# A change to a kernel

A Trainium2 kernel in raw Bass. Each change is traced through the code before it is run; then its result is given, and at the end why.

## The inputs

From the reference program:

~~~python
D_MODEL = 1024
BATCH = 1
SEQ = 512
DEPTH = 2
N_MIXERS = 2
HEAD_DIM = 64
V_DIM = 2 * HEAD_DIM
N_HEADS = D_MODEL // V_DIM
QK_WIDTH = N_HEADS * 2 * HEAD_DIM
V_WIDTH = N_HEADS * V_DIM
ROT_DIM = HEAD_DIM // 4
ROPE_THETA = 500000.0
Q_BLOCK = 128
CONV_WIDTH = 3
CONV_DIM = D_MODEL
D_FF = 4 * D_MODEL
EPS = 1e-6
N_ATTN = (DEPTH + 1) // 2
N_CONV = DEPTH // 2
N_A_LAYERS = DEPTH // 2
N_B_LAYERS = DEPTH - N_A_LAYERS
DN_ALPHA = (2 * DEPTH) ** 0.25
DN_BETA = (8 * DEPTH) ** -0.25
SSD_EXPAND = 2
SSD_D_INNER = SSD_EXPAND * D_MODEL
SSD_HEAD_DIM = 64
SSD_N_HEADS = SSD_D_INNER // SSD_HEAD_DIM
SSD_N_GROUPS = 8
SSD_HEADS_PER_GROUP = SSD_N_HEADS // SSD_N_GROUPS
SSD_D_STATE = 128
SSD_CONV = 4
SSD_CHUNK = 128
SSD_GN = SSD_N_GROUPS * SSD_D_STATE
SSD_CONV_DIM = SSD_D_INNER + 2 * SSD_GN
SSD_IN_DIM = 2 * SSD_D_INNER + 2 * SSD_GN + SSD_N_HEADS
SSD_DT_MIN = 0.001
SSD_DT_MAX = 0.1
MLA_N_HEADS = D_MODEL // 128
MLA_Q_RANK = 384
MLA_KV_RANK = 256
MLA_NOPE = 128
def setup_inputs(seed=0):
    out = dict(first_inputs(seed))
    for name, value in second_inputs(seed + 1).items():
        if name != "x":
            out[name + "_2"] = value
    return out
def setup_inputs(seed=0):
    import zlib
    import numpy as np
    out = dict(_drawn_inputs(seed))
    spreads = {}
    factors = {'attn_lambda_q2': 8.0,
     'norm_mlp_post': 3.092,
     'ssd_conv_b_2': 8.0,
     'ssd_D_2': 8.0,
     'ssd_norm_g_2': 8.0,
     'kv_norm_g_2': 8.0,
     'kv_up_k_2': 3.083,
     'q_down_proj_2': 2.676,
     'q_norm_g_2': 8.0,
     'q_up_proj_2': 2.731,
     'ffn_conv_b_2': 6.678}
    for name, (base, spread) in spreads.items():
        noise = np.random.default_rng([zlib.crc32(name.encode()), seed]).standard_normal(out[name].shape)
        drawn = base * np.exp(spread * noise) if base else spread * noise
        out[name] = __import__('jax').numpy.asarray(drawn.astype(out[name].dtype))
    for name, factor in factors.items():
        out[name] = (out[name] * factor).astype(out[name].dtype)
    return out
~~~

## The kernel

This version passes the check below. Parts that the changes do not touch are left out, as marked.

~~~python
import math
from contextlib import ExitStack, contextmanager
import numpy as np
import concourse.bass as bass
from concourse import mybir
F32 = mybir.dt.float32
F32R = mybir.dt.float32r
I32 = mybir.dt.int32
ACT = mybir.ActivationFunctionType
ALU = mybir.AluOpType
AX_X = mybir.AxisListType.X
P = 128
T = 512
TB = T // P
D = 1024
DT_ = D // P
# ... lines 17 to 23 left out
HALF_ROT = 8
# ... lines 25 to 36 left out
FFN_T = FFN // P
FFN_HALVES = (10, 12)
MLA_NOPE, MLA_ROPE = 128, 64
# ... lines 40 to 62 left out
class Stage:
    def __init__(self, name, iters, slabs, ring):
        self.name, self.iters, self.slabs, self.ring = name, iters, slabs, ring
        self.first = None
# ... lines 67 to 71 left out
class Slab:
    def __init__(self, slot, k, width, source, use, freed):
        self.slot, self.k, self.width, self.source, self.use, self.freed = slot, k, width, source, use, freed
def loop(eng, n, start=0):
    return range(start, n)
SECTIONS = ("attention", "mlp 0", "conv", "mlp 1", "ssd", "ffn 0", "mla", "ffn 1")
def program(nc, a, out, sections=SECTIONS):
# ... lines 79 to 83 left out
    xT = sb("xT", [P, DT_, T])
    acc = sb("acc", [P, DT_, T])
# ... lines 86 to 101 left out
    tmp = sb("tmp", [P, 6, T])
# ... lines 103 to 106 left out
    ps = ctx.enter_context(nc.psum_tensor("ps", [P, 8, T], F32))
# ... lines 108 to 112 left out
    stat4, rstd4, half4 = sm[:, 0:4], sm[:, 4:8], sm[:, 8:12]
# ... lines 114 to 120 left out
    half_mean, shift_left, shift_sq = (ln[:, 4 * k:4 * k + 4] for k in range(3))
    def new(name):
        return ctx.enter_context(nc.semaphore(name))
    class s:
# ... lines 125 to 130 left out
        shifted = new("shifted")
        ln_small = new("ln_small")
        pre_sq = new("pre_sq")
        pre_sum = new("pre_sum")
        pre_stat = new("pre_stat")
# ... lines 136 to 140 left out
        cross_bc = new("cross_bc")
        acc_sq = new("acc_sq")
        half_sum = new("half_sum")
        factor_done = new("factor_done")
# ... lines 145 to 155 left out
        x_new = new("x_new")
# ... lines 157 to 270 left out
    def v(name, j=0):
        if isinstance(j, int):
            return vec[:, V[name] + j:V[name] + j + 1]
        return vec[:, bass.ds(j + V[name], 1)]
# ... lines 275 to 296 left out
    for section in sections:
# ... lines 298 to 307 left out
        elif section.startswith("mlp"):
            layer = int(section[-1])
# ... lines 310 to 313 left out
        elif section.startswith("ffn"):
            layer = int(section[-1])
# ... lines 316 to 379 left out
    def load_slabs(sp, first, end, behind=None):
# ... lines 381 to 391 left out
    class Split:
        def __init__(self):
            self.hi_next = self.lo_next = 0
# ... lines 395 to 452 left out
    def tally(name, n):
        tallies[name] = tallies.get(name, 0) + n
        return tallies[name] - n
    class Dense:
        def __init__(self, st, xh, xl, parts, ready, kind, gather=None, from_parts=False, tail=0):
            self.gather, self.from_parts, self.tail = gather, from_parts, tail
            self.shift = gather == "sums"
            self.st, self.xh, self.xl, self.parts, self.ready, self.kind = st, xh, xl, parts, ready, kind
            self.tiles = len(st.slabs) // parts
            self.ring = 4 if tail else min(self.tiles, 4)
            self.bank = 4 if parts > 1 or (self.tiles > 4 and not tail) else 0
            self.full = DT_ - tail
            self.before = acc_before[0]
            acc_before[0] += self.full
            if self.shift:
                self.f0, self.sh0 = next_tally("gathered"), tally("shifted", DT_)
                self.v0 = {x: tally(x, n) for x, n in (("cross_stat", 3), ("cross_var", 3), ("cross_bc", 5))}
                self.sum_bank = 3 if parts > 1 else 7
            self.g0 = tally("sq_sum", self.full + 1 + 2 * tail) if gather else 0
            self.sq0 = tally("acc_sq", self.full + 2 * tail) if gather else 0
# ... lines 473 to 509 left out
        def tensor(self, pe):
            st = self.st
            for n, i, t in self.order()[self.early:]:
# ... lines 513 to 515 left out
                for q in range(self.parts):
                    pos = t * self.parts + q
                    multiply(pe, st, pos, i, ps[:, self.bank_of(n), :], self.xh, self.xl, x0, first=q == 0,
                             last=q == self.parts - 1, ready=self.between(pe, n, x0), j0=self.rows.get(n, 0))
# ... lines 520 to 548 left out
        def shift_spread(self, pe):
# ... lines 550 to 553 left out
            end.then_inc(s.cross_bc, 1)
        def shift_mean(self, dve):
# ... lines 556 to 558 left out
            dve.wait_ge(s.cross_bc, self.v0["cross_bc"] + 1)
        def shifts(self):
            return (2, 3, 4, 5, 0, 1, 6, 7) if self.ahead else (2, 0, 1, 3, 4, 5, 6, 7)
        def shift_tile(self, dve, n):
            shift = ps[:, self.sum_bank, :]
# ... lines 564 to 568 left out
        def wait_shift(self, eng, n):
            eng.wait_ge(s.shifted, self.sh0 + self.shifts().index(n) + 1)
# ... lines 571 to 657 left out
        def evict(self, dve, n, po, cols=slice(0, T)):
# ... lines 659 to 666 left out
        def vector(self, dve):
# ... lines 668 to 672 left out
            for j, i, t in self.order():
# ... lines 674 to 683 left out
                if self.gather:
                    dve.wait_ge(s.acc_sq, j + (self.sq0 + 1))
                    src = tmp[:, 4 + j % 2, :]
                    dve.wait_ge(s.sq_sum, j + (SEED + self.g0 + 1))
                    dve.tensor_tensor(gather, gather, src, ALU.add).then_inc(s.sq_sum, 1)
# ... lines 689 to 692 left out
        def done(self, eng, j):
            eng.wait_ge(s.acc_done, SEED + self.before + j + 1)
    tiles_before = [0]
    hidden_before = [0]
    class Up:
        def __init__(self, st, h, norm):
            self.norm = norm
            self.st, self.h, self.tiles = st, h, 4
            self.before = tiles_before[0]
            tiles_before[0] += self.tiles * st.iters
            self.hid = hidden_before[0]
            hidden_before[0] += self.tiles * st.iters
            self.sq = squares_before[0]
            squares_before[0] += self.tiles * st.iters
# ... lines 707 to 718 left out
        def scalar(self, act):
            for i in loop(act, self.st.iters):
                for t in range(4):
# ... lines 722 to 728 left out
                    act.activation(tile(bh, 4 * i + t), tmp[:, 2 + t % 2, :], ACT.Copy).then_inc(s.hid_hi, 1)
        def vector(self, dve):
            for i in loop(dve, self.st.iters):
                for t in range(4):
# ... lines 733 to 736 left out
                    dve.tensor_tensor(tile(bl, 4 * i + t), tmp[:, 2 + t % 2, :],
                                      tile(bh, 4 * i + t).bitcast(F32), ALU.subtract).then_inc(s.hid_lo, 1)
# ... lines 739 to 749 left out
    def half_columns(half):
        return slice(half * T // 2, (half + 1) * T // 2)
    class Reduction:
# ... lines 753 to 755 left out
        def __init__(self, n, width, eps, bank, bank_in=7, squares=None):
            self.bank_in = bank_in
            self.n, self.scale, self.eps, self.bank = n, 1.0 / width, eps, bank
            self.r, self.s0, self.p = Reduction.count, Reduction.stats, Reduction.pows
            self.q0 = Reduction.sq
            Reduction.count += 1
            Reduction.stats += n
            Reduction.pows += 1
            Reduction.sq += squares or n
        sq = 0
        def square(self, act, j, src, to):
            act.wait_ge(s.stat_used, SEED + self.s0 + j - 1)
            act.activation(tmp[:, to, :], src, ACT.Square).then_inc(s.stat_in, 1)
        def stat(self, pe, j):
            pe.wait_ge(s.stat_in, self.q0 + j + 1)
            src = tmp[:, 4 + j % 2, :]
# ... lines 772 to 779 left out
        def gpsimd(self, pool):
            pool.wait_ge(s.var_done, self.r + 1)
            pool.tensor_tensor(rstd4, stat4, half4, ALU.pow).then_inc(s.rstd_done, 1)
        def ready(self, eng):
            eng.wait_ge(s.bc_done, self.r + 1)
    class Deferred:
        def __init__(self, gain, layer):
            self.gain, self.layer = gain, layer
            self.h = tally("h", 2 * DT_)
            self.p0, self.a0 = tally("pre_sq", DT_), tally("pre_sum", DT_)
            self.s0 = tally("pre_stat", 1)
            self.f = tally("factor", 2)
        def square(self, act, j):
            if j > 1:
                act.wait_ge(s.pre_sum, self.a0 + j - 1)
            act.activation(tmp[:, 4 + j % 2, :], xT[:, j, :], ACT.Square).then_inc(s.pre_sq, 1)
        def add_up(self, pool, j):
            pool.wait_ge(s.pre_sq, self.p0 + j + 1)
            if j == 0:
                pool.tensor_copy(gather, tmp[:, 4, :]).then_inc(s.pre_sum, 1)
            else:
                pool.wait_ge(s.pre_sum, self.a0 + j)
                pool.tensor_tensor(gather, gather, tmp[:, 4 + j % 2, :], ALU.add).then_inc(s.pre_sum, 1)
        def stat(self, pe):
            pe.wait_ge(s.pre_sum, self.a0 + DT_)
# ... lines 805 to 807 left out
            end.then_inc(s.pre_stat, 1)
        def vector(self, dve):
            dve.wait_ge(s.pre_stat, self.s0 + 1)
            dve.tensor_scalar(r_two, ps[:, 7, 0:4], 1.0 / D, EPS, ALU.mult, ALU.add).then_inc(s.factor_done, 1)
            dve.wait_ge(s.factor_done, self.f + 1)
            dve.scalar_tensor_tensor(r_four, r_two, EPS, r_two, ALU.mult, ALU.mult).then_inc(s.factor_done, 1)
        def wait_factor(self, eng):
            eng.wait_ge(s.factor_done, self.f + 2)
        def ready(self, pe, k):
            pe.wait_ge(s.h_lo, self.h + k + 1)
    class DeferredSpread:
        def __init__(self, gain, layer):
            self.gain, self.layer = gain, layer
            self.red = Reduction(DT_ + 1, D, EPS, 7, bank_in=5, squares=DT_)
            self.h = tally("h", 2 * DT_)
        def ready(self, pe, k):
            pe.wait_ge(s.h_lo, self.h + k + 1)
    class Plain:
        gain = None
        def __init__(self):
            self.h = tally("h", 2 * DT_)
        def ready(self, pe, k):
            pe.wait_ge(s.h_lo, self.h + k + 1)
    class PreNorm:
        BANK = 4
        def __init__(self, gain, layer):
            self.gain, self.layer = gain, layer
            self.h = tally("h", DT_)
            self.g0, self.sq0 = tally("sq_sum", DT_ + 1), tally("acc_sq", DT_)
            self.v0 = {x: tally(x, 1) for x in ("cross_stat", "cross_var", "cross_rstd", "cross_bc")}
        def g(self, j):
            return v(self.gain, self.layer * DT_ + j)
        def scalar(self, act):
            split.hi(act, 1)
            act.wait_ge(s.vec_in, 16)
            for j in range(DT_):
                x_loaded(act, j)
                act.activation(hh[:, j, :], xT[:, j, :], ACT.Copy, scale=self.g(j)).then_inc(s.h_hi, 1)
                if j % 4 == 3:
                    split.hi(act, 2 + j // 4)
            for j in range(DT_):
                act.wait_ge(s.sq_sum, SEED + self.g0 + j)
                act.activation(ps[:, j % 2, :], xT[:, j, :], ACT.Square).then_inc(s.acc_sq, 1)
# ... lines 851 to 854 left out
        def vector(self, dve):
# ... lines 856 to 858 left out
            for j in range(DT_):
                dve.wait_ge(s.h_hi, self.h + j + 1)
                dve.scalar_tensor_tensor(hl[:, j, :], xT[:, j, :], self.g(j), hh[:, j, :].bitcast(F32), ALU.mult,
                                         ALU.subtract).then_inc(s.h_lo, 1)
# ... lines 863 to 876 left out
        def spread(self, pe):
# ... lines 878 to 880 left out
            end.then_inc(s.cross_bc, 1)
        def tables(self, dve):
            dve.wait_ge(s.cross_bc, self.v0["cross_bc"] + 1)
# ... lines 884 to 888 left out
        def gpsimd(self, pool):
            split.lo(pool, 3)
            pool.wait_ge(s.cross_var, self.v0["cross_var"] + 1)
            pool.tensor_tensor(rstd4, stat4, half4, ALU.pow).then_inc(s.cross_rstd, 1)
        def ready(self, pe, k):
            pe.wait_ge(s.h_lo, self.h + k + 1)
    class Crossing:
        STAT, SPREAD = (5, 9)
        def __init__(self, gain, layer, dense, then):
            self.gain, self.layer, self.dense, self.then = gain, layer, dense, then
            self.next = None
            d = dense
            self.tail = list(range(DT_ - d.tail, DT_))
            self.split_at = d.st.end
            if d.parts > 1:
                self.bank = {(0, 7): 7, (1, 7): 4}
                self.scratch = 6
            else:
                self.bank = {(0, 6): 4, (0, 7): 5, (1, 6): 6, (1, 7): 7}
                self.scratch = 4
            n = 2 * d.tail
            self.m0, self.e0 = tally("tail_mm", d.tail), tally("tail_acc", n)
# ... lines 911 to 916 stand in the diff
            d = self.dense
            st, cols = d.st, half_columns(half)
            for n in self.tail:
                i, t = n // d.tiles, n % d.tiles
                po = ps[:, self.bank[half, n], cols]
                self.bank_free(pe, half, n)
                x0 = 0
                for q in range(d.parts):
# ... lines 925 to 927 left out
                    for j in range(slab.k):
                        w = slice(j * slab.width, (j + 1) * slab.width)
                        end = product(pe, po, wh[:, slab.slot, w], wl[:, slab.slot, w], d.xh[:, x0 + j, cols],
                                      d.xl[:, x0 + j, cols], x0 + j == 0, q == d.parts - 1 and j == slab.k - 1)
# ... lines 932 to 938 left out
        def bank_free(self, pe, half, n):
# ... lines 940 to 942 left out
            if d.shift and d.parts == 1 and not d.ahead:
# ... lines 944 to 946 left out
        def head_products(self, pe, half):
            parts = self.next.head(pe)
            cols = half_columns(half)
# ... lines 950 to 967 left out
        def tensor(self, pe):
# ... lines 969 to 978 left out
            if not self.next:
# ... lines 980 to 991 left out
        def tail_square(self, act, half, n):
            bank, cols, k = self.bank[half, n], half_columns(half), self.number(half, n)
            act.wait_ge(s.tail_acc, self.e0 + k + 1)
            act.activation(ps[:, bank, cols], acc[:, n, cols], ACT.Square).then_inc(s.acc_sq, 1)
        def scalar(self, act):
            split.hi(act, self.split_at + self.ahead())
            for n in self.tail:
# ... lines 999 to 1011 stand in the diff
        def ahead(self):
            return self.next.ahead if self.next else 0
        def tail_out(self, dve, half, n):
            d, k = self.dense, self.number(half, n)
            if half == 0:
# ... lines 1017 to 1019 left out
            cols = half_columns(half)
            d.evict(dve, n, ps[:, self.bank[half, n], cols], cols).then_inc(s.tail_acc, 1)
        def tail_sum(self, dve, half, n):
            k, cols = self.number(half, n), half_columns(half)
            dve.wait_ge(s.acc_sq, self.q0 + k + 1)
            dve.wait_ge(s.sq_sum, self.a0 + k)
            room = self.squares[:, cols]
            dve.tensor_tensor(room, room, ps[:, self.bank[half, n], cols], ALU.add).then_inc(s.sq_sum, 1)
        def vector(self, dve):
            for n in self.tail:
                self.tail_out(dve, 0, n)
                self.tail_sum(dve, 0, n)
            self.variance(dve, 0)
            for j in range(self.early_firsts):
                self.first(dve, 0, j)
# ... lines 1035 to 1041 stand in the diff
                        self.first_low(dve)
# ... lines 1043 to 1049 stand in the diff
                        self.tail_out(dve, 1, DT_ - 1)
                    if half == 0 and j == total:
                        self.tail_sum(dve, 1, DT_ - 1)
                    if half == 0 and j == factor:
                        self.variance(dve, 1)
        early_firsts = 0
        def spread_mean(self, pe, half):
            pass
        def power(self, pool, half):
            b = slice(2 * half, 2 * half + 2)
            pool.wait_ge(s.cross_var, self.v1 + half + 1)
            pool.tensor_tensor(rstd4[:, b], stat4[:, b], half4[:, b], ALU.pow).then_inc(s.cross_rstd, 1)
        def low(self, eng, half, j):
            cols = half_columns(half)
            eng.wait_ge(s.h_hi, self.then.h + half * DT_ + j + 1)
            eng.tensor_tensor(hl[:, j, cols], self.source(j)[:, cols], hh[:, j, cols].bitcast(F32),
                              ALU.subtract).then_inc(s.h_lo, 1)
        def gpsimd(self, pool):
            if self.dense.ahead:
                split.lo(pool, self.split_at + self.ahead() - 1)
                self.power(pool, 0)
                split.lo(pool, self.split_at + self.ahead())
            else:
# ... lines 1073 to 1079 stand in the diff
                self.low(pool, 0, j)
                if j == 3:
                    self.power(pool, 1)
            split.lo(pool, self.split_at + self.ahead() + 1)
            for j in range(DT_):
                self.low(pool, 1, j)
            split.lo(pool, self.split_at + self.ahead() + self.next.more)
        def done(self, eng, j, half=1):
            eng.wait_ge(s.x_new, self.x + half * DT_ + j + 1)
    class SquareCrossing(Crossing):
        squares = gather
        def __init__(self, gain, layer, dense, then, factor=None):
            super().__init__(gain, layer, dense, then())
            self.factor = factor
            self.s1, self.v1, self.b1 = tally("cross_stat", 2), tally("cross_var", 2), tally("cross_bc", 2)
            self.n = tally("norm", 2 * DT_)
# ... lines 1096 to 1102 left out
        def spread(self, pe, half):
            bank = self.bank[half, DT_ - 1]
            pe.wait_ge(s.cross_rstd, self.r0 + half + 1)
            for b in (2 * half, 2 * half + 1):
                end = pe.transpose(ps[:, bank, b * P:(b + 1) * P], rstd4[:, b:b + 1].to_broadcast([P, P]), ident)
            end.then_inc(s.cross_bc, 1)
        def source(self, j):
            return acc[:, j, :] if self.then.gain else xT[:, j, :]
        def high(self, act, half, j):
            cols = half_columns(half)
            act.wait_ge(s.x_new, self.x + half * DT_ + j + 1)
            if self.then.gain:
                g = v(self.then.gain, self.then.layer * DT_ + j)
                if half == 0 and j == 0:
                    act.activation(hh[:, j, cols], xT[:, j, cols], ACT.Copy, scale=g).then_inc(s.h_hi, 1)
                    return
                act.activation(hh[:, j, cols], xT[:, j, cols], ACT.Copy, scale=g)
                act.activation(acc[:, j, cols], xT[:, j, cols], ACT.Copy, scale=g).then_inc(s.h_hi, 1)
            else:
                act.activation(hh[:, j, cols], xT[:, j, cols], ACT.Copy).then_inc(s.h_hi, 1)
        def first_value(self, dve):
            pass
        def first_low(self, dve):
# ... lines 1126 to 1128 left out
            cols = half_columns(0)
            dve.wait_ge(s.h_hi, self.then.h + 1)
            dve.scalar_tensor_tensor(hl[:, 0, cols], xT[:, 0, cols], v(self.then.gain, self.then.layer * DT_),
                                     hh[:, 0, cols].bitcast(F32), ALU.mult, ALU.subtract).then_inc(s.h_lo, 1)
        def variance(self, dve, half):
# ... lines 1134 to 1136 left out
            if self.factor:
                self.factor.wait_factor(dve)
# ... lines 1139 to 1142 left out
        def first(self, dve, half, j):
            cols = half_columns(half)
            if j == 0:
                dve.wait_ge(s.cross_bc, self.b1 + half + 1)
            room = ps[:, self.scratch, 256 * (j % 2):256 * (j % 2) + 256]
            dve.scalar_tensor_tensor(room, acc[:, j, cols], v(self.gain, self.layer * DT_ + j),
                                     ps[:, self.bank[half, DT_ - 1], cols], ALU.mult, ALU.mult).then_inc(s.normed, 1)
        def second(self, dve, half, j):
            cols, k = half_columns(half), half * DT_ + j
            room = ps[:, self.scratch, 256 * (j % 2):256 * (j % 2) + 256]
            dve.wait_ge(s.normed, self.n + k + 1)
            dve.tensor_tensor(xT[:, j, cols], xT[:, j, cols], room, ALU.add).then_inc(s.x_new, 1)
    class LayerCrossing(Crossing):
        squares = gather2
        def __init__(self, gain, bias, layer, dense, last=False):
            super().__init__(gain, layer, dense, None if last else Plain())
            self.bias = bias
            self.s1, self.v1, self.b1 = (dense.v0[x] + 1 for x in ("cross_stat", "cross_var", "cross_bc"))
            self.n, self.c0 = tally("norm", 2 * DT_), tally("shifted", 2 * DT_)
            self.l0 = tally("ln_small", 4)
            self.f1 = dense.f0 + dense.summed()
            if dense.ahead:
# ... lines 1165 to 1170 stand in the diff
                pe.wait_ge(s.shifted, self.dense.sh0 + DT_)
        def stat(self, pe, half):
            n0 = half * T // 2
            parts = [(gather, 0)] + [(acc[:, n, :], 0) for n in range(self.dense.summed(), DT_)] + [(gather2, 2)]
            pe.wait_ge(s.gathered, self.f1)
            if half and self.dense.parts == 1:
                pe.wait_ge(s.sq_sum, self.a0 + self.number(1, DT_ - 2) + 1)
            for k, (src, to) in enumerate(parts):
                if k == 1:
                    pe.wait_ge(s.tail_acc, self.e0 + self.number(half, DT_ - 1) + 1)
                if src is gather2:
                    pe.wait_ge(s.sq_sum, self.a0 + self.number(half, DT_ - 1) + 1)
                for b in range(2):
                    c = n0 + b * P
                    end = pe.matmul(self.sums(half, to + b), src[:, c:c + P], ones[:, 0:1],
# ... lines 1186 to 1188 left out
        def spread_half(self, pe, half, src, to):
            for b in range(2):
                c = 2 * half + b
                end = pe.transpose(to[:, b * P:(b + 1) * P], src[:, c:c + 1].to_broadcast([P, P]), ident)
            return end
        def mean(self, half):
            bank = self.bank[half, DT_ - 1] if half else 5 if self.dense.parts > 1 else self.bank[0, DT_ - 2]
            return ps[:, bank, half_columns(1 - half)]
        def rstd(self, half):
            return ps[:, self.bank[half, DT_ - 1], half_columns(half)]
        def spread_mean(self, pe, half):
            pe.wait_ge(s.ln_small, self.l0 + 2 * half + 1)
            self.spread_half(pe, half, shift_left, self.mean(half)).then_inc(s.cross_bc, 1)
        def spread(self, pe, half):
            pe.wait_ge(s.cross_rstd, self.r0 + half + 1)
            self.spread_half(pe, half, rstd4, self.rstd(half)).then_inc(s.cross_bc, 1)
# ... lines 1205 to 1214 stand in the diff
                act.activation(hh[:, j, cols], acc[:, j, cols], ACT.Identity, bias=b, scale=g).then_inc(s.h_hi, 1)
                if k == 0:
                    return
            act.activation(xT[:, j, cols], acc[:, j, cols], ACT.Identity, bias=b, scale=g).then_inc(s.x_new, 1)
        def first_value(self, dve):
            cols = half_columns(0)
            g, b = v(self.gain, self.layer * DT_), v(self.bias, self.layer * DT_)
            dve.wait_ge(s.normed, self.n + 1)
            dve.tensor_scalar(xT[:, 0, cols], acc[:, 0, cols], g, b, ALU.mult, ALU.add).then_inc(s.x_new, 1)
        def first_low(self, dve):
            self.low(dve, 0, 0)
        def low(self, eng, half, j):
            self.done(eng, j, half)
            super().low(eng, half, j)
        def variance(self, dve, half):
            dve.wait_ge(s.cross_stat, self.s1 + half + 1)
            b = slice(2 * half, 2 * half + 2)
            dve.tensor_scalar(shift_left[:, b], self.sums(half, 0, 2), 1.0 / D, None, ALU.mult)\
                .then_inc(s.ln_small, 1)
            dve.wait_ge(s.ln_small, self.l0 + 2 * half + 1)
            dve.scalar_tensor_tensor(shift_sq[:, b], self.sums(half, 0, 2), 1.0 / D, shift_left[:, b], ALU.mult,
                                     ALU.mult).then_inc(s.ln_small, 1)
            dve.wait_ge(s.ln_small, self.l0 + 2 * half + 2)
            dve.scalar_tensor_tensor(stat4[:, b], self.sums(half, 2, 2), 1.0 / D, shift_sq[:, b], ALU.mult,
                                     ALU.subtract).then_inc(s.cross_var, 1)
        def first(self, dve, half, j):
            if j == 0:
                dve.wait_ge(s.cross_bc, self.b1 + (4 if half else 1))
# ... lines 1243 to 1249 stand in the diff
            dve.wait_ge(s.shifted, self.c0 + k + 1)
            dve.tensor_tensor(m, m, self.rstd(half), ALU.mult).then_inc(s.normed, 1)
    ORDER = (3, 2, 0, 1)
    SCORED = {3: (1, 2), 2: (5, 6), 0: (5, 6), 1: (8, 8)}
    MAXED = {3: 1, 2: 3, 0: 3, 1: 4}
    SCORE = {(c, 3): (c, 0) for c in range(2)} | {(c, 2): (2 + c, 0) for c in range(2)}
    SCORE |= {(c, 0): (2 + c, 384) for c in range(2)} | {(c, 1): (4, 256 * c) for c in range(2)}
    def score_place(h, c, b):
        return (6, 0) if (c, b) == (1, 1) and 0 < h < HEADS - 1 else SCORE[c, b]
    POFF = {0: 0, 1: 128, 2: 384, 3: 768}
    def attended(eng_transpose, src, done):
        for kt in (0, 1, 3, 2):
            bank, off = TRI[kt]
            for b in range(kt, TB):
                end = eng_transpose(ps[:, bank, off + (b - kt) * P:off + (b - kt + 1) * P],
                                    src[:, POFF[b] + kt * P:POFF[b] + (kt + 1) * P], ident)
            if kt != 1:
                end.then_inc(done, 1)
    class DiffAttention:
# ... lines 1269 to 1272 left out
        def __init__(self, st, h):
            self.st, self.h = st, h
# ... lines 1275 to 1328 left out
        def rotate(self, sp, h, c):
# ... lines 1330 to 1334 left out
            for base in (0, 64):
                for half in range(2):
                    to, src = (slice(base + x * HALF_ROT, base + (x + 1) * HALF_ROT) for x in (half, 1 - half))
                    sp.dma_start(tmp[to, 3 + c, :], tmp[src, c, :]).then_inc(s.rotated[c], 16)
# ... lines 1339 to 1349 left out
        def tensor(self, pe):
# ... lines 1351 to 1355 left out
            for c in range(3):
                multiply(pe, self.st, c, 0, ps[:, 5 + c, :], hh, hl, 0,
                         ready=(lambda j: self.h.ready(pe, j), None, norm)[c])
# ... lines 1359 to 1398 left out
        def exps(self, act, h):
            for n, b in enumerate(ORDER):
                act.wait_ge(s.negmax, 4 * h + MAXED[b])
                for c in range(2):
                    bank, off = score_place(h, c, b)
                    w = (b + 1) * P
                    act.activation(self.prob[c][:, POFF[b]:POFF[b] + w], ps[:, bank, off:off + w], ACT.Exp,
                                   bias=nm[:, 2 * n + c:2 * n + c + 1], scale=64 ** -0.5,
                                   accum_out=den[:, 2 * n + c:2 * n + c + 1]).then_inc(s.exp_done, 1)
        def raw(self, act, h, c, more=True):
            wait_product(act, self.st, c, h)
            act.activation(tmp[:, c, :], ps[:, 5 + c, :], ACT.Copy).then_inc(s.raw_done, 1)
            if more:
                hi_after(act, self.st, c, h)
        def probs_hi(self, act, h):
            for b in range(3):
                act.wait_ge(s.at_done, 3 * h + b + 1)
                act.activation(bh[:, self.A_ + b, 0:TRI_W[b]], ps[:, b, 0:TRI_W[b]], ACT.Copy).then_inc(s.at_hi, 1)
# ... lines 1417 to 1421 left out
        def qk_hi(self, act, h):
            act.wait_ge(s.rope_done, 6 * h + 3)
            act.activation(bh[:, self.Q_, :], tmp[:, 0, :], ACT.Copy).then_inc(s.qk_hi, 1)
            act.wait_ge(s.rope_done, 6 * h + 6)
            act.activation(bh[:, self.K_, :], tmp[:, 1, :], ACT.Copy).then_inc(s.qk_hi, 1)
        def v_hi(self, act, h):
            act.wait_ge(s.vt_done, h + 1)
            act.wait_ge(s.cross_rstd, 1)
            for b in range(TB):
                k = slice(b * P, (b + 1) * P)
                act.activation(bh[:, self.V_, k], ps[:, 7, k], ACT.Copy, scale=rstd4[:, b:b + 1]).then_inc(s.v_hi, 1)
        def out_hi(self, act, h):
            act.wait_ge(s.ot_done, h + 1)
            act.activation(tile(bh, h), ps[:, 7, :], ACT.Copy, scale=subg).then_inc(s.ot_hi, 1)
# ... lines 1436 to 1487 left out
        def probs_lo(self, dve, h):
            for b in range(3):
                dve.wait_ge(s.at_hi, 3 * h + b + 1)
                w = slice(0, TRI_W[b])
                dve.tensor_tensor(bl[:, self.A_ + b, w], ps[:, b, w], bh[:, self.A_ + b, w].bitcast(F32),
                                  ALU.subtract).then_inc(s.at_lo, 1)
# ... lines 1494 to 1508 left out
        def qk_lo(self, dve, h):
            dve.wait_ge(s.qk_hi, 2 * h + 1)
            dve.tensor_tensor(bl[:, self.Q_, :], tmp[:, 0, :], bh[:, self.Q_, :].bitcast(F32),
                              ALU.subtract).then_inc(s.qk_lo, 1)
            dve.wait_ge(s.qk_hi, 2 * h + 2)
            dve.tensor_tensor(bl[:, self.K_, :], tmp[:, 1, :], bh[:, self.K_, :].bitcast(F32),
                              ALU.subtract).then_inc(s.qk_lo, 1)
        def v_low(self, dve, h):
            dve.wait_ge(s.v_hi, TB * h + TB)
            for b in range(TB):
                k = slice(b * P, (b + 1) * P)
                dve.scalar_tensor_tensor(bl[:, self.V_, k], ps[:, 7, k], rstd4[:, b:b + 1],
                                         bh[:, self.V_, k].bitcast(F32), ALU.mult, ALU.subtract).then_inc(s.v_lo, 1)
        def out_lo(self, dve, h):
            dve.wait_ge(s.ot_hi, h + 1)
            dve.scalar_tensor_tensor(tile(bl, h), ps[:, 7, :], subg, tile(bh, h).bitcast(F32),
                                     ALU.mult, ALU.subtract).then_inc(s.ot_lo, 1)
# ... lines 1526 to 1559 left out
        def ready(self, pe, k):
            pe.wait_ge(s.ot_lo, SEED + k + 1)
    class ShortConv:
        r, r_squared = cb[:, 0, :], cb[:, 1, :]
        def __init__(self, st, h):
            self.st, self.h = st, h
            self.hid = hidden_before[0]
            hidden_before[0] += DT_
# ... lines 1568 to 1584 left out
        def scalar(self, act):
            for j in range(DT_):
                act.wait_ge(s.stat_used, SEED + self.h.red.s0 + j - 1)
                act.activation(ps[:, 6 + j % 2, :], xT[:, j, :], ACT.Square).then_inc(s.stat_in, 1)
            for i in loop(act, 4):
                for u in range(2):
                    if i == 0 and u == 0:
                        split.hi(act, self.st.at(2, 1))
                        self.h.red.ready(act)
                        act.activation(self.r, ps[:, 7, :], ACT.Copy).then_inc(s.conv_factor, 1)
                        act.activation(self.r_squared, ps[:, 7, :], ACT.Square).then_inc(s.conv_factor, 1)
                    act.wait_ge(s.conv_u, 2 * i + (SEED + u + 1))
                    act.activation(tmp[:, 3 * u + 2, :], tmp[:, 3 * u + 1, :], ACT.Copy,
                                   scale=v("conv_w", 16 + 2 * i + u)).then_inc(s.conv_scaled, 1)
                    hi_after(act, self.st, 3 * u + 1, i)
                    act.wait_ge(s.gated, 2 * i + (SEED + u + 1))
                    act.activation(tile(bh, 2 * i + u), tmp[:, 3 * u, :], ACT.Copy).then_inc(s.hid_hi, 1)
# ... lines 1602 to 1622 left out
        def vector(self, dve):
# ... lines 1624 to 1626 left out
            for i in loop(dve, 4):
                for u in range(2):
# ... lines 1629 to 1647 left out
                    dve.tensor_tensor(tile(bl, 2 * i + u), t0, tile(bh, 2 * i + u).bitcast(F32),
                                      ALU.subtract).then_inc(s.hid_lo, 1)
# ... lines 1650 to 1652 left out
    class GatedUp:
        def __init__(self, st, layer, tile0, h):
            self.fresh = tile0 == 0
            self.st, self.w0, self.b0, self.h = st, layer * 3 * 2 * FFN_T + tile0, layer * 2 * FFN_T + tile0, h
            self.before = tally("ffn_bank", 4 * st.iters)
            self.n = tally("ffn_tiles", 2 * st.iters)
            self.hid = hidden_before[0]
            hidden_before[0] += 2 * st.iters
# ... lines 1661 to 1674 left out
        def scalar(self, act):
            for i in loop(act, self.st.iters):
                for u in range(2):
                    act.wait_ge(s.hid_lo, 2 * i + (self.hid + u - 1))
                    for n in range(2):
                        wait_product(act, self.st, 2 * u + n, i)
                        act.activation(tmp[:, 3 * u + n, :], ps[:, 2 * u + n, :], ACT.Identity,
                                       bias=v("ffn_b", 2 * i + (self.b0 + n * FFN_T + u)),
                                       scale=self.taps(n, 2, i, u)).then_inc(s.ffn_scaled, 1)
                        hi_after(act, self.st, 2 * u + n, i)
                    act.wait_ge(s.conv_read, 4 * i + (SEED + self.before + 2 * u + 1))
                    act.activation(tmp[:, 3 * u + 2, :], tmp[:, 3 * u, :], ACT.Tanh, scale=0.5).then_inc(s.ffn_gate, 1)
# ... lines 1687 to 1709 left out
    class Latents:
# ... lines 1711 to 1713 left out
        scale = (MLA_NOPE + MLA_ROPE) ** -0.5
        q_scale = oss
        def __init__(self, st, h):
            self.st, self.h = st, h
            self.kv = Reduction(2, KV_RANK, EPS, 6)
            self.q = Reduction(3, Q_RANK, EPS, 6)
            self.v0 = {x: tally(x, 2) for x in ("cross_var", "cross_rstd")}
            self.b0 = tally("cross_bc", 1)
# ... lines 1722 to 1864 left out
    class LatentAttention:
# ... lines 1866 to 1871 left out
        scale = (MLA_NOPE + MLA_ROPE) ** -0.5
        def __init__(self, st, lat):
            self.st, self.lat = st, lat
# ... lines 1875 to 1981 left out
        def exps(self, act, h):
            for n, b in enumerate((3, 2, 0, 1)):
# ... lines 1984 to 1986 left out
                act.activation(self.prob[:, POFF[b]:POFF[b] + w], ps[:, bank, off:off + w], ACT.Exp,
                               bias=nm[:, n:n + 1], scale=Latents.q_scale[:, b:b + 1],
# ... lines 1989 to 2007 left out
        def value_views(self):
            for n, bank in enumerate(self.V_BANK):
                for e in range(2):
                    src = ps[:, bank, :].rearrange("p (b e c) -> p b e c", b=2, e=2)[:, :, e, :]
# ... lines 2012 to 2113 left out
        def ready(self, pe, k):
# ... lines 2115 to 2117 left out
    class StepSizes:
        def __init__(self, st, ssd):
            self.st, self.ssd = st, ssd
# ... lines 2121 to 2198 left out
    class Ssd:
# ... lines 2200 to 2206 left out
        def __init__(self, st, half, steps, before):
            self.before = before
            self.st, self.g0, self.i0, self.steps = st, GROUPS // 2 * half, half, steps
        def bank_of(self, i, pos):
            return (4, 6, 7)[pos - 3] if i + self.g0 == 0 and pos > 2 else pos % 3
        def project(self, pe, i, pos, ready=None):
# ... lines 2213 to 2329 left out
        def scaled(self, act, i, n):
# ... lines 2331 to 2338 left out
            act.activation(tmp[:, 1 + n, :], ps[:, self.bank_of(i, n), :], ACT.Identity, bias=self.conv_col(i, n, 4),
                           scale=self.conv_col(i, n, 3)).then_inc(s.sc_scaled, 1)
# ... lines 2341 to 2348 left out
        def bc_high(self, act, i, n):
# ... lines 2350 to 2352 left out
            act.activation(bh[:, self.B_ + n, :], tmp[:, 1 + n, :], ACT.Copy).then_inc(s.bc_hi, 1)
# ... lines 2354 to 2361 left out
        def x_copy(self, act, i):
            for c in range(2):
                act.wait_ge(s.x_nat, 2 * (i + self.g0) + c + 1)
                act.activation(self.x_turned[:, c, :], ps[:, 3 + c, :], ACT.Copy).then_inc(s.x_copied, 1)
        def head_exps(self, act, j, k):
# ... lines 2367 to 2369 left out
            for r in range(TB):
# ... lines 2371 to 2373 left out
                act.activation(e, e, ACT.Exp, bias=neg_cum[:, c:c + 1]).then_inc(s.e_done, 1)
        def y_copy(self, act, i, p):
# ... lines 2376 to 2378 left out
            act.activation(self.y[p], ps[:, 6, :], ACT.Copy).then_inc(s.y_copied, 1)
# ... lines 2380 to 2389 left out
        def y_high(self, act, i):
            for p in range(2):
                act.wait_ge(s.y_norm, 2 * (i + self.g0) + p + 1)
                act.activation(tile(bh, 2 * i + p), self.y[p], ACT.Copy).then_inc(s.y_hi, 1)
# ... lines 2394 to 2462 left out
        def mask_sums(self, eng, j, pair):
            eng.wait_ge(s.decay_in[pair], 32 * (j + 1))
            for k in (2 * pair, 2 * pair + 1):
                flat = self.decay[k].rearrange("p a t -> p (a t)")
                for blocks in (self.decay[k][:, 0:2, 0:P], flat[:, 896:1152].rearrange("p (a t) -> p a t", a=2)):
                    eng.tensor_tensor(blocks, blocks, causal, ALU.add).then_inc(s.e_arg, 1)
# ... lines 2469 to 2494 left out
        def bc_low(self, dve, i, n):
            dve.wait_ge(s.bc_hi, 2 * (i + self.g0) + n + 1)
            dve.tensor_tensor(bl[:, self.B_ + n, :], tmp[:, 1 + n, :], bh[:, self.B_ + n, :].bitcast(F32),
                              ALU.subtract).then_inc(s.bc_lo, 1)
# ... lines 2499 to 2528 left out
        def y_low(self, dve, i):
            j = i + self.g0
            for p in range(2):
                dve.wait_ge(s.y_hi, 2 * j + p + 1)
                dve.tensor_tensor(tile(bl, 2 * i + p), self.y[p], tile(bh, 2 * i + p).bitcast(F32),
                                  ALU.subtract).then_inc(s.y_lo, 1)
# ... lines 2535 to 2613 left out
        def ready(self, pe, k):
            pe.wait_ge(s.y_lo, SEED + 2 * self.g0 + k + 1)
    class Start:
        def __init__(self, norm):
            self.norm = norm
# ... lines 2619 to 2639 left out
        def vector(self, dve):
# ... lines 2641 to 2657 left out
            dve.scalar_tensor_tensor(lam, self.norm.attention.lam_exp, -LAMBDA_INIT, lam2[:, 0:1],
                                     ALU.add, ALU.subtract).then_inc(s.lam_done, 1)
            dve.wait_ge(s.lam_done, 5)
        def scalar(self, act):
            self.norm.scalar(act)
        def tensor(self, pe):
            pass
        def gpsimd(self, pool):
            self.norm.gpsimd(pool)
            split.lo(pool, lead(stream[0]))
# ... lines 2668 to 2680 stand in the diff
    def add(step):
        steps.append(step)
        return step
    x, h, d = None, None, None
    for n, section in enumerate(sections):
        last = n == len(sections) - 1
        following = "" if last else sections[n + 1]
# ... lines 2688 to 2693 left out
        if section == "attention":
# ... lines 2695 to 2697 left out
            d = att.out = add(Dense(st_o, bh, bl, 1, att.ready, "copy", "squares", tail=2))
            d.begin(2, (5, 6, 3, 0, 1, 2))
            crossing = add(SquareCrossing("mix_post", 0, d, next_input))
            x, h = crossing.done, crossing.then
        elif section == "conv":
            hid = hidden_before[0]
            crossing.next = add(ShortConv(st_conv, h))
            d = add(Dense(st_cout, bh, bl, 1, hidden_ready(hid), "copy", "squares", tail=2))
            crossing = add(SquareCrossing("mix_post", 1, d, next_input))
            x, h = crossing.done, crossing.then
        elif section.startswith("mlp"):
            layer = int(section[-1])
# ... lines 2710 to 2718 left out
            crossing = add(SquareCrossing("mlp_post", layer, d, next_input, factor=norm))
            x, h = crossing.done, crossing.then
        elif section.startswith("ffn"):
            layer = int(section[-1])
            for half in range(2):
                up, down = st_ffn[layer, half]
                hid = hidden_before[0]
                first = add(GatedUp(up, layer, half * FFN_HALVES[0], h))
                if half == 0:
                    crossing.next = first
                kind = ("residual",) if half == 0 else ("add", "sums", False, 1)
                d = add(Dense(down, bh, bl, 2, hidden_ready(hid), *kind))
            h = crossing = add(LayerCrossing("ln_ffn_g", "ln_ffn_b", layer, d, last=last))
            x = h.done
        elif section == "mla":
            crossing.next = add(Latents(st_lat, h))
            lat = add(LatentAttention(st_mla, crossing.next))
            d = lat.out = add(Dense(st_mo, bh, bl, 1, lat.ready, "residual", "sums", tail=2))
            d.begin(2, (4, 7, 0, 1, 2, 3))
            h = crossing = add(LayerCrossing("ln_mix_g", "ln_mix_b", 1, d))
            x = h.done
        elif section == "ssd":
            sizes = add(StepSizes(st_dt, st_ssd[0][0]))
            crossing.next = sizes
            for half in range(2):
                ssd = add(Ssd(st_ssd[half][0], half, sizes, d))
                kind = ("residual", None, True) if half == 0 else ("add", "sums", False, 2)
                d = ssd.out = add(Dense(st_ssd[half][1], bh, bl, 1, ssd.ready, *kind))
# ... lines 2747 to 2753 stand in the diff
            steps[0].sync(sp)
            def behind(sp, n):
                h, c = divmod(n - RING - att.st.first, 3)
                if 0 <= h < HEADS and c < 2:
                    att.rotate(sp, h, c)
                if slabs[n].freed == st_ssd[0][0].at(4, 0):
# ... lines 2760 to 2768 left out
            steps[-1].sync(sp)
        @block.gpsimd
        def _(pool):
# ... lines 2772 to 2774 left out
            for step in steps[:-1]:
                step.gpsimd(pool)
        @block.scalar
        def _(act):
            for step in steps[:-1]:
# ... lines 2780 to 2842 left out
        for half in range(2):
# ... lines 2844 to 2864 left out
~~~

## The check

Each version is built for the chip and then run in the instruction-level simulator with its race detector on. The run must end, and the outputs must be finite and agree with the reference within bounds. A version can fail by a data race, a semaphore race, a deadlock, NaN or inf, wrong values, a read of memory that it has not written, or a refusal by the build. The simulator fills memory that was never written with NaN and refuses most reads of bytes that still belong to an earlier tile.

## Change 1, to the kernel above

~~~diff
--- before.py
+++ after.py
@@ -911,6 +911,7 @@
             self.q0, self.a0 = d.sq0 + d.full, SEED + d.g0 + d.full + 1
             self.r0 = tally("cross_rstd", 2)
             self.x = tally("x", 2 * DT_)
+            self.own = DT_
         def number(self, half, n):
             return half * len(self.tail) + n - self.tail[0]
         def tail_products(self, pe, half):
@@ -999,13 +1000,15 @@
                 self.tail_square(act, 0, n)
             for n in self.tail[:-1]:
                 self.tail_square(act, 1, n)
-            for j in range(DT_):
+            for j in range(self.own):
+                if not self.next:
+                    self.copy_factors(act, j)
                 self.high(act, 0, j)
                 if j == (1 if self.next else 0):
                     self.tail_square(act, 1, DT_ - 1)
             if self.next:
                 split.hi(act, self.split_at + self.ahead() + 1)
-            for j in range(DT_):
+            for j in range(self.own):
                 self.high(act, 1, j)
             if self.next:
                 split.hi(act, self.split_at + self.ahead() + self.next.more)
@@ -1035,7 +1038,7 @@
             for n in self.tail[:-1]:
                 self.tail_out(dve, 1, n)
             for half in range(2):
-                for j in range(DT_):
+                for j in range(self.own):
                     if half or j >= self.early_firsts:
                         self.first(dve, half, j)
                     if half == 0 and j == 1 and self.next:
@@ -1043,7 +1046,7 @@
                     self.second(dve, half, j)
                     if half == 0 and j == 0 and self.next:
                         self.first_value(dve)
-                    out, total, factor = (1, 2, 5) if self.next else (0, 1, 3)
+                    out, total, factor = (1, 2, 5) if self.next else (0, 1, 2)
                     if half == 0 and j == out:
                         for n in self.tail[:-1]:
                             self.tail_sum(dve, 1, n)
@@ -1073,7 +1076,7 @@
                 split.lo(pool, self.split_at + self.ahead())
                 self.power(pool, 0)
             if not self.next:
-                self.power(pool, 1)
+                self.last_tiles(pool)
                 return
             pool.wait_ge(s.h_lo, self.then.h + 1)
             for j in range(1, DT_):
@@ -1165,6 +1168,10 @@
                 self.STAT, self.SPREAD = 11, 15
             tally("gathered", dense.summed())
             self.h = 0 if last else self.then.h
+            if last:
+                self.own = DT_ - 2
+                self.copied, self.sub0, self.mul0, self.out0 = (tally(x, 4) for x in ("factor_done", "pre_stat",
+                                                                                      "pre_sum", "pre_sq"))
         def bank_free(self, pe, half, n):
             super().bank_free(pe, half, n)
             if self.dense.parts == 1 and (half, n) == (1, DT_ - 1):
@@ -1205,10 +1212,52 @@
         def sums(self, half, first, count=1):
             bank, at = 6 if self.dense.parts > 1 else self.bank[1, DT_ - 2] if half else 0, T // 2 + 4 * half + first
             return ps[:, bank, at:at + count]
+        def copy_of(self, half, n):
+            return tmp[:, half, half_columns(n)]
+        def copy_factors(self, act, j):
+            def copy(half, n, ready, src):
+                act.wait_ge(s.cross_bc, self.b1 + ready)
+                act.activation(self.copy_of(half, n), src, ACT.Copy).then_inc(s.factor_done, 1)
+            if j == 0:
+                copy(0, 0, 1, self.mean(0))
+                copy(0, 1, 2, self.rstd(0))
+            if j == 4:
+                copy(1, 0, 3, self.mean(1))
+            if j == 5:
+                copy(1, 1, 4, self.rstd(1))
+        def last_tiles(self, pool):
+            def shift(half, k):
+                m = acc[:, self.own + k, half_columns(half)]
+                pool.wait_ge(s.factor_done, self.copied + 2 * half + 1)
+                pool.tensor_tensor(m, m, self.copy_of(half, 0), ALU.subtract).then_inc(s.pre_stat, 1)
+            def scale(half, k):
+                j, cols = self.own + k, half_columns(half)
+                m = acc[:, j, cols]
+                pool.wait_ge(s.factor_done, self.copied + 2 * half + 2)
+                pool.wait_ge(s.pre_stat, self.sub0 + 2 * half + k + 1)
+                pool.tensor_tensor(m, m, self.copy_of(half, 1), ALU.mult).then_inc(s.pre_sum, 1)
+                pool.wait_ge(s.pre_sum, self.mul0 + 2 * half + k + 1)
+                g, b = v(self.gain, self.layer * DT_ + j), v(self.bias, self.layer * DT_ + j)
+                pool.tensor_scalar(xT[:, j, cols], m, g, b, ALU.mult, ALU.add).then_inc(s.pre_sq, 1)
+            shift(0, 0)
+            shift(0, 1)
+            scale(0, 0)
+            self.power(pool, 1)
+            scale(0, 1)
+            shift(1, 0)
+            shift(1, 1)
+            scale(1, 0)
+            scale(1, 1)
+        LAST_ORDER = (0, 1, 2, 6, 3, 4, 5, 7)
+        def last_done(self, eng, j, half):
+            if j < self.own:
+                eng.wait_ge(s.x_new, self.x + half * self.own + j + 1)
+            else:
+                eng.wait_ge(s.pre_sq, self.out0 + 2 * half + j - self.own + 1)
         def source(self, j):
             return xT[:, j, :]
         def high(self, act, half, j):
-            cols, k = half_columns(half), half * DT_ + j
+            cols, k = half_columns(half), half * self.own + j
             act.wait_ge(s.normed, self.n + k + 1)
             g, b = v(self.gain, self.layer * DT_ + j), v(self.bias, self.layer * DT_ + j)
             if self.next:
@@ -1243,7 +1292,7 @@
             m = acc[:, j, half_columns(half)]
             dve.tensor_tensor(m, m, self.mean(half), ALU.subtract).then_inc(s.shifted, 1)
         def second(self, dve, half, j):
-            k = half * DT_ + j
+            k = half * self.own + j
             m = acc[:, j, half_columns(half)]
             if j == 0:
                 dve.wait_ge(s.cross_bc, self.b1 + 2 * half + 2)
@@ -2668,13 +2717,13 @@
     def x_loaded(eng, j):
         eng.wait_ge(s.x_in[j // 2], 16)
     class Finish:
-        def __init__(self, waits):
-            self.waits = waits
+        def __init__(self, crossing):
+            self.crossing = crossing
         def sync(self, sp):
             for half in range(2):
                 cols = half_columns(half)
-                for j in range(DT_):
-                    self.waits(sp, j, half)
+                for j in self.crossing.LAST_ORDER:
+                    self.crossing.last_done(sp, j, half)
                     sp.dma_start(out[j * P:(j + 1) * P, cols], xT[:, j, cols]).then_inc(s.out_done, 16)
             sp.wait_ge(s.out_done, 16 * 2 * DT_)
     steps = []
@@ -2747,7 +2796,7 @@
                 d.begin(3, ((3, 4, 5, 6, 3, 4, 5, 6), (0, 1, 2, 3, 4, 5))[half], half == 1)
             h = crossing = add(LayerCrossing("ln_mix_g", "ln_mix_b", 0, d))
             x = h.done
-    steps.append(Finish(x))
+    steps.append(Finish(crossing))
     with nc.Block() as block:
         @block.sync
         def _(sp):
~~~

### Trace

1. The hunks, in order.
 - `Crossing.__init__`: adds `own = DT_` (8).
 - `scalar`: loops over `own`, and calls `copy_factors` when there is no `next`.
 - `vector`: loops over `own`; the variance step for the last crossing moves from j = 3 to j = 2.
 - `gpsimd`: `power(pool, 1)` becomes `last_tiles(pool)`.
 - `LayerCrossing.__init__`: if `last`, `own = 6`, and four tallies of 4 under "factor_done", "pre_stat", "pre_sum" and "pre_sq".
 - New `copy_of` (tmp slots 0 and 1), `copy_factors`, `last_tiles`, `LAST_ORDER` and `last_done`; `high` numbers by `own`.
 - `second` numbers by `own`.
 - `Finish` takes the crossing and stores in the order 0, 1, 2, 6, 3, 4, 5, 7.

2. Geometry of the last crossing. It belongs to "ffn 1", whose second `Dense` has two parts and `tail` = 1. Thus `self.bank` = {(0,7): 7, (1,7): 4}. `mean(0)` is bank 5, columns 256:512. `rstd(0)` is bank 7, columns 0:256. `mean(1)` is bank 4, columns 0:256, and `rstd(1)` is bank 4, columns 256:512.

3. Do the Vector counts still hold with six tiles? `first` and `second` run for j = 0..5 in each half. `second` waits `shifted >= c0 + k + 1` with k = 6*half + j: 1 for (0,0), 4 for (0,3), 7 for (1,0), 12 for (1,5). Each `first` adds one to `shifted`, so these agree. `high` waits on `normed` with the same k. `last_done` waits x_new at x + 6*half + j + 1, and ScalarE adds one per tile in that order. The tallies of 16 reserve more than is used, but nothing follows the last crossing. This closes.

4. Does variance at j = 2 stall? It waits `cross_stat`, which needs the half-1 tail sum. With no `next`, `out` = 0 and `total` = 1, so `tail_sum(dve, 1, 7)` is issued at j = 1, before j = 2. ScalarE issues `tail_square(act, 1, 7)` after j = 0. On ScalarE, `copy_factors(0)` first waits for cross_bc counts 1 and 2, the half-0 spreads. They need power(0), which GpSimd issues before `last_tiles`. No cycle shows in the printed lines; the PE order is left out.

5. Operand legality. GpSimd reads `acc`, `tmp` and `vec` and writes `acc` and `xT`, all SBUF. The PSUM factors are copied by ScalarE first, which respects the Trainium skill's PSUM page rule that GpSimd has no access to PSUM. The `[P, 1]` scalars come from `vec`. Legal.

6. Who writes `tmp[:, half, half_columns(n)]` before GpSimd reads it? ScalarE does, by
 `act.activation(self.copy_of(half, n), src, ACT.Copy).then_inc(s.factor_done, 1)`.
 GpSimd guards its read by `pool.wait_ge(s.factor_done, self.copied + 2 * half + 1)`. The question is the base `self.copied`. It comes from `tally("factor_done", 4)`, and `tally` returns the running total kept under that exact name.

7. Earlier users of the semaphore `factor_done`: `Deferred.vector` increments it twice, once on `r_two` and once on `r_four`. Its base is `self.f = tally("factor", 2)`, so the name charged is "factor", not "factor_done". The other three names match: "pre_sq" and "pre_sum" are tallied by 8, "pre_stat" by 1, and each is also the semaphore's name. On the printed lines "factor_done" starts at 0, so `self.copied` = 0.

8. Is `Deferred` really in use? The mlp branch builds `SquareCrossing("mlp_post", ..., factor=norm)`, and `variance` calls `self.factor.wait_factor(dve)`. Among the printed norm classes only `Deferred` has `wait_factor`. The assignment of `norm` is in left-out lines 2710 to 2718, but that call supports it. With two mlp sections, `factor_done` stands at 4 when the last crossing begins.

9. Run GpSimd by hand. After `power(pool, 0)`, `shift(0, 0)` waits `factor_done >= 0 + 0 + 1`. The value is 4, so it passes at once and reads `tmp[:, 0, 0:256]`. ScalarE writes those bytes only after `cross_bc >= b1 + 1`. Nothing on the GpSimd side waits for that write: `power(0)` waited only for `cross_var`. `shift(0, 1)` has the same hole. `scale(0, 0)` waits `factor_done >= 2`, also met already, and reads `tmp[:, 0, 256:512]`, written by ScalarE after `cross_bc >= b1 + 2`. That spread itself needs the power just issued. The half-1 waits are for 3 and 4, and both are met by the stale 4. All four copies are therefore read unordered with their writes: a read/write race in SBUF, which could also feed old `tmp` data into tiles 6 and 7.

10. The other three bases: `shift` adds one each to `pre_stat` in the order (0,0), (0,1), (1,0), (1,1), and `scale` waits sub0 + 2*half + k + 1. The mult and output chains follow the same pattern. The names agree, and `last_done` reads `pre_sq` at out0 + 2*half + (j - 6) + 1. Closed.

11. PSUM bank use of the copies. `copy(1, 0, 3, self.mean(1))` reads bank 4 once cross_bc reaches 3. `spread(pe, 1)` then writes `rstd(1)` in the same bank, in other columns, and waits only for `cross_rstd`. `first` waits `b1 + 4` for half 1, which keeps VectorE out of bank 4 until both spreads are done; the new copy does not. The copy of `mean(0)` likewise reads bank 5 from the same count, b1 + 1, at which VectorE's `first` starts reading it. The Trainium skill's PSUM page says two engines on one bank and quadrant at once collide, disjoint columns and reads against reads included. This is a second hazard of the same class.

12. GpSimd's access to `acc` tile 7, half 1: `shift(1, 1)` follows `power(1)`, which waits cross_var of half 1, which follows `stat`, which waits `tail_acc`. That closes; tile 6 was summed earlier.

13. Weighing. The stale base of `factor_done` removes the ordering between ScalarE's `tmp` writes and GpSimd's reads on every schedule. The bank 4 and bank 5 overlaps point the same way. Wrong values could follow, but the race detector is forecast to report the unordered access first. A semaphore-race report is the nearest alternative, since old increments meet the wait; those increments are, however, long complete and ordered.

Verdict before the run: it fails with a data race (chance of passing: 5 in 100).

### Result

The version failed with a data race.

~~~text
PsumBankConflict: PSUM bank conflict (core 0): Activation READ(ps) and the earlier DVE READ(ps) both use PSUM bank 5, partitions 0-31, and nothing orders them: the earlier instruction is DVE instruction #2054 and engine Activation is only synchronized with DVE instructions through #2050.
Prior Instruction I-10031 : DVE TensorTensor out=[dt.float32@acc_set+512:[[4096, 128], [1, 256]]] in=[dt.float32@acc_set+512:[[4096, 128], [1, 256]], dt.float32@ps_set+2816:[[4096, 128], [1, 256]]] op=AluOpType.subtract  update:S[shifted]++1
Current Instruction I-6013 : ACT Activation wait:S[cross_bc]>=27 out=[dt.float32@tmp_set:[[3072, 128], [1, 256]]] in=[dt.float32@ps_set+2816:[[4096, 128], [1, 256]], 0, 1, 0] func=ActivationFunctionType.Copy  update:S[factor_done]++1
~~~

## Trying a fix

Step 11 found this: ScalarE's `copy(0, 0, 1, self.mean(0))`, waiting `cross_bc` >= 27, and DVE #2054, the subtract in `first` that updates `shifted`, both read bank 5. One reader engine is needed. The unreported stale base of steps 6 to 9 needs "factor".

~~~diff
--- before.py
+++ after.py
@@ -1002,6 +1002,4 @@
                 self.tail_square(act, 1, n)
             for j in range(self.own):
-                if not self.next:
-                    self.copy_factors(act, j)
                 self.high(act, 0, j)
                 if j == (1 if self.next else 0):
@@ -1171,5 +1169,5 @@
             if last:
                 self.own = DT_ - 2
-                self.copied, self.sub0, self.mul0, self.out0 = (tally(x, 4) for x in ("factor_done", "pre_stat",
+                self.copied, self.sub0, self.mul0, self.out0 = (tally(x, 4) for x in ("factor", "pre_stat",
                                                                                       "pre_sum", "pre_sq"))
         def bank_free(self, pe, half, n):
@@ -1215,15 +1213,6 @@
         def copy_of(self, half, n):
             return tmp[:, half, half_columns(n)]
-        def copy_factors(self, act, j):
-            def copy(half, n, ready, src):
-                act.wait_ge(s.cross_bc, self.b1 + ready)
-                act.activation(self.copy_of(half, n), src, ACT.Copy).then_inc(s.factor_done, 1)
-            if j == 0:
-                copy(0, 0, 1, self.mean(0))
-                copy(0, 1, 2, self.rstd(0))
-            if j == 4:
-                copy(1, 0, 3, self.mean(1))
-            if j == 5:
-                copy(1, 1, 4, self.rstd(1))
+        def copy_factor(self, dve, half, n, src):
+            dve.tensor_copy(self.copy_of(half, n), src).then_inc(s.factor_done, 1)
         def last_tiles(self, pool):
             def shift(half, k):
@@ -1291,4 +1280,6 @@
                 dve.wait_ge(s.cross_bc, self.b1 + (4 if half else 1))
             m = acc[:, j, half_columns(half)]
+            if j == 0 and not self.next:
+                self.copy_factor(dve, half, 0, self.mean(half))
             dve.tensor_tensor(m, m, self.mean(half), ALU.subtract).then_inc(s.shifted, 1)
         def second(self, dve, half, j):
@@ -1298,4 +1289,6 @@
                 dve.wait_ge(s.cross_bc, self.b1 + 2 * half + 2)
             dve.wait_ge(s.shifted, self.c0 + k + 1)
+            if j == 0 and not self.next:
+                self.copy_factor(dve, half, 1, self.rstd(half))
             dve.tensor_tensor(m, m, self.rstd(half), ALU.mult).then_inc(s.normed, 1)
     ORDER = (3, 2, 0, 1)
~~~

VectorE alone now reads the factors, and its half-1 copies follow the wait for `b1 + 4`, when both bank 4 spreads are complete. The four increments keep the order GpSimd expects, and the "factor" base counts those of `Deferred`. No wait cycle appears: `power(pool, 0)` precedes GpSimd's first copy wait. The risk lies in left-out lines: another use of `tmp` slots 0 and 1, or a further hazard hidden behind the first. Chance of passing: 82 in 100.

The patched version passed the check.

The run confirms that the patched version passes the check; it was not run on a chip. Neither the bank hunks nor the "factor" base was tested alone. The patch cures the fault: the factor copies and the other reads of the factors are now all VectorE's, and the collision is between two engines. It gives up copying on ScalarE, so VectorE does four extra copies, while GpSimd keeps tiles 6 and 7. VectorE alone reads the PSUM factors; "reads the factors" omits GpSimd's reads of the `tmp` copies. "One reader engine is needed" is too strict: two engines may read the bank if waits keep their reads apart.

## Why change 1 failed

By the Trainium skill's PSUM page, ScalarE and VectorE must not touch one PSUM bank and quadrant at once, reads against reads included. Before the change VectorE was the only printed reader of the spread factors, and it waited for both half-1 spreads before it read either. The change let ScalarE's copy of `mean(0)` and VectorE's `first` start on the same count, `b1 + 1`, with nothing between them. A chip could be harmed: the same page records `PSUM_COLLISION` and wrong data where such reads overlap in time.

The trace in hindsight. The forecast of a data race was right, and step 11 decided it.

Step 13 ranked the stale `factor_done` base above it; the message names the bank. That base looks like a real second fault, and the patched version tallies "factor" and so lacks it. Its failure was not run, and the value 4 in step 8 rests on left-out lines.

Step 4 is false in part. Of counts 1 and 2 it says "They need power(0)". Count 1 comes from `spread_mean`, which waits only for `ln_small`; count 2 alone needs the power.

Step 11's bank 4 hazard stood too, not run; in the patched version the half-1 copies follow VectorE's wait for `b1 + 4`. Step 11 left out bank 7: ScalarE's copy of `rstd(0)` and VectorE's `second` both read it from `b1 + 2`, unordered; the patch removes that pair too. The PE order in step 4 stays unprinted.

To carry over. When a change adds an access to a PSUM bank and quadrant that another engine also reads or writes, check that a wait or a chain of waits orders the two: a shared wait on the producer's semaphore releases both at once. When a semaphore is reused, check that its base is tallied under the name its earlier users charge.
